# A change to a kernel

A Trainium2 kernel in Tile. Each change is traced through the code before it is run; then its result is given, and at the end why.

## The inputs

From the reference program:

~~~python
D_MODEL = 1024
BATCH = 1
SEQ = 512
DEPTH = 2
CHUNK = 64
EPS = 1e-6
HEAD_DIM = 64
H_A = D_MODEL // (2 * HEAD_DIM)
A_PREV_CHUNKS = 8
MAX_REL_DIST = 256
H_B = D_MODEL // (2 * HEAD_DIM)
H_B_KV = H_B // 4
B_WINDOW = 128
B_PREV_CHUNKS = B_WINDOW // CHUNK
ATTN_PROJ = 3 * H_A * HEAD_DIM + H_B * HEAD_DIM + 2 * H_B_KV * HEAD_DIM
D_INNER = 2 * D_MODEL
SSM_HEAD_DIM = 64
SSM_HEADS = D_INNER // SSM_HEAD_DIM
SSM_GROUPS = 4
SSM_STATE = 128
SSM_CONV = 4
SSD_CHUNK = 64
SSM_CONV_CH = D_INNER + 2 * SSM_GROUPS * SSM_STATE
SSM_PROJ = D_INNER + SSM_CONV_CH + SSM_HEADS
D_FF = ((8 * D_MODEL // 3 + 127) // 128) * 128
FFN_CONV = 3
N_A_LAYERS = DEPTH // 2
N_B_LAYERS = DEPTH - N_A_LAYERS
CONV_WIDTH = 31
DIFF_HEADS = 8
DIFF_HEAD_DIM = 64
DIFF_V_DIM = 2 * DIFF_HEAD_DIM
ROT_DIM = DIFF_HEAD_DIM // 4
ROPE_THETA = 500000.0
Q_BLOCK = 128
MEM_TOKENS = 256
MEM_HEADS = 4
MEM_HEAD_DIM = D_MODEL // MEM_HEADS
FFN_HIDDEN = -(-(8 * D_MODEL) // (3 * 256)) * 256
def setup_inputs(seed=0):
    out = dict(first_inputs(seed))
    for name, value in second_inputs(seed + 1).items():
        if name != "x":
            out[name + "_2"] = value
    return out
def setup_inputs(seed=0):
    import zlib
    import numpy as np
    out = dict(_drawn_inputs(seed))
    spreads = {}
    factors = {'q_norm_a': 7.153,
     'k_norm_a': 7.672,
     'q_norm_b': 5.0,
     'k_norm_b': 4.255,
     'ffn_conv_b': 3.245,
     'norm_mix_2': 5.823,
     'norm_mem_2': 8.0,
     'norm_ffn_2': 4.509,
     'norm_final_2': 25.63,
     'conv_b_pw1_2': 8.0,
     'conv_b_dw_2': 4.812,
     'conv_ln_g_2': 4.957,
     'conv_ln_b_2': 8.0,
     'conv_b_pw2_2': 5.491,
     'kv_norm_2': 6.828,
     'diff_lambda_q1_2': 3.634,
     'diff_lambda_k1_2': 7.067,
     'diff_lambda_k2_2': 7.846,
     'diff_subln_g_2': 170.124,
     'sinks': 64.0}
    for name, (base, spread) in spreads.items():
        noise = np.random.default_rng([zlib.crc32(name.encode()), seed]).standard_normal(out[name].shape)
        drawn = base * np.exp(spread * noise) if base else spread * noise
        out[name] = __import__('jax').numpy.asarray(drawn.astype(out[name].dtype))
    for name, factor in factors.items():
        out[name] = (out[name] * factor).astype(out[name].dtype)
    return out
~~~

## The kernel

This version passes the check below. Parts that the changes do not touch are left out, as marked.

~~~python
import math
from contextlib import ExitStack
import numpy as np
import concourse.bass as bass
import concourse.tile as tile
from concourse import mybir
F32 = mybir.dt.float32
F32R = mybir.dt.float32r
I32 = mybir.dt.int32
AF = mybir.ActivationFunctionType
ALU = mybir.AluOpType
AX = mybir.AxisListType
PSUM = bass.MemoryType.PSUM
P = 128
T = 512
D = 1024
KD = D // P
FF = 2816
KF = FF // P
MT = 256
# ... lines 21 to 45 left out
class WeightStream:
    def __init__(self, k, plan, ahead):
        self.k, self.plan, self.ahead = k, plan, ahead
        self.loaded = 0
        self.split = 0
        self.used = 0
        self.raw, self.ready = {}, {}
    def _load(self, upto):
        k = self.k
        while self.loaded < min(upto, len(self.plan)):
            key, src, kt, n, sp = self.plan[self.loaded]
            raw = k.wpool.tile([P, 1024], F32, tag="raw", name=f"raw{self.loaded}", bufs=k.RAW)
            k.nc.sync.dma_start(out=raw[:, : kt * n].rearrange("p (k n) -> p k n", n=n), in_=src)
            self.raw[self.loaded] = raw
            self.loaded += 1
    def _split(self, upto):
        k = self.k
        while self.split < min(upto, len(self.plan)):
            i = self.split
            key, src, kt, n, sp = self.plan[i]
            raw = self.raw.pop(i)
            m = kt * n
            if sp:
                hi = k.wpool.tile([P, 1024], F32R, tag="whi", name=f"whi{i}", bufs=k.SPL)
                lo = k.wpool.tile([P, 1024], F32R, tag="wlo", name=f"wlo{i}", bufs=k.SPL)
                k.nc.scalar.copy(out=hi[:, :m], in_=raw[:, :m])
                k.nc.vector.tensor_tensor(out=lo[:, :m], in0=raw[:, :m], in1=hi[:, :m].bitcast(F32), op=ALU.subtract)
                v = lambda t: t[:, :m].rearrange("p (k n) -> p k n", n=n)
                self.ready[i] = (v(hi), v(lo))
            else:
                self.ready[i] = (raw[:, :m].rearrange("p (k n) -> p k n", n=n), None)
            self.split += 1
    def get(self, key, ahead=None):
        i = self.used
        assert self.plan[i][0] == key, (self.plan[i][0], key)
        self.used += 1
        ahead = self.ahead if ahead is None else ahead
        self._load(i + 1 + ahead + 1)
        self._split(i + 1 + ahead)
        return self.ready.pop(i)
class K:
# ... lines 87 to 94 stand in the diff
        self.uid = 0
        tp = lambda **kw: ctx.enter_context(tc.tile_pool(**kw))
        self.cpool = tp(name="const", bufs=1)
        self.wpool = tp(name="weights", bufs=1)
        self.xpool = tp(name="resid", bufs=1)
        self.hpool = tp(name="h", bufs=1)
        self.tpool = tp(name="temps", bufs=2)
        self.ps = tp(name="psum", bufs=2, space=PSUM)
        self.acc_tags = ["acc", "tp", "o"]
        self.acc_i = 0
    def name(self, s):
        self.uid += 1
        return f"{s}_{self.uid}"
    def tmp(self, tag, shape=(P, T), dt=F32, bufs=None, pool=None):
        return (pool or self.tpool).tile(list(shape), dt, tag=tag, name=self.name(tag), bufs=bufs or 2)
    def bank(self, tag):
        return self.ps.tile([P, T], F32, tag=tag, name=self.name(tag), bufs=2)
    def acc(self):
        t = self.acc_tags[self.acc_i % len(self.acc_tags)]
        self.acc_i += 1
        return self.bank(t)
    def prm(self, name, i=0, n=1, rows=P):
        o = _OFF[name] + i
        return self.prm_t[:rows, o : o + n]
    def mm(self, out, lhsT, rhs, start, stop):
        self.nc.tensor.matmul(out=out, lhsT=lhsT, rhs=rhs, start=start, stop=stop)
    def tt(self, out, a, b, op, eng=None):
        (eng or self.nc.vector).tensor_tensor(out=out, in0=a, in1=b, op=op)
    def stt(self, out, a, s, b, op0, op1, eng=None):
        (eng or self.nc.vector).scalar_tensor_tensor(out=out, in0=a, scalar=s, in1=b, op0=op0, op1=op1)
    def ts(self, out, a, s1, op0, s2=None, op1=None, eng=None):
        e = eng or self.nc.vector
        if s2 is None:
            e.tensor_scalar(out=out, in0=a, scalar1=s1, scalar2=None, op0=op0)
        else:
            e.tensor_scalar(out=out, in0=a, scalar1=s1, scalar2=s2, op0=op0, op1=op1)
    def act(self, out, a, func, **kw):
        self.nc.scalar.activation(out=out, in_=a, func=func, **kw)
    def split(self, hi, lo, src):
        self.nc.scalar.copy(out=hi, in_=src)
        self.tt(lo, src, hi.bitcast(F32), ALU.subtract)
    def transpose(self, out, in_):
        n = in_.shape[0]
        self.nc.tensor.transpose(out, in_, self.ident[:n, :n])
    def rsqrt(self, out, v, shape, tag, pool=None):
        nc = self.nc
        s = self.tmp("rs_i" + tag, shape, I32, 1, pool)
        t = self.tmp("rs_t" + tag, shape, F32, 1, pool)
        self.ts(s, v.bitcast(I32), 1, ALU.logical_shift_right)
        self.ts(s, s, -1, ALU.mult, 1597463007, ALU.add)
        y = s.bitcast(F32)
        for it in range(3):
            self.stt(t, y, -0.5, y, ALU.mult, ALU.mult)
            self.tt(t, t, v, ALU.mult)
            self.stt(out, t, 1.5, y, ALU.add, ALU.mult)
            y = out
    def block(self, keys, hi, lo, kts, out, first=True, last=True, n=None):
        kk = 0
        tot = len(kts)
        for key in keys:
            whi, wlo = self.ws.get(key)
            for c in range(whi.shape[1]):
                k = kts[kk]
                self.mm(out, whi[:, c, :], hi[k], first and kk == 0, False)
                self.mm(out, whi[:, c, :], lo[k], False, False)
                self.mm(out, wlo[:, c, :], hi[k], False, last and kk == tot - 1)
                kk += 1
        assert kk == tot
    def proj(self, name, j, hi, lo, pt=None):
        pt = self.acc() if pt is None else pt
        self.block([(name, j)], hi, lo, list(range(len(hi))), pt)
        return pt
    def proj2(self, a, b, hi, lo, tags=None, late=1):
        pts = [self.acc() if tags is None else self.bank(tags[i]) for i in range(2)]
        ws = [self.ws.get(a), self.ws.get(b, self.ws.ahead - 1)]
        n = len(hi)
        for ks in (range(n - late), range(n - late, n)):
            for pt, (whi, wlo) in zip(pts, ws):
                for k in ks:
                    self.mm(pt, whi[:, k, :], hi[k], k == 0, False)
                    self.mm(pt, whi[:, k, :], lo[k], False, False)
                    self.mm(pt, wlo[:, k, :], hi[k], False, k == n - 1)
        return pts
    def proj_tok(self, name, half, hi, lo, evac):
        pts = [self.bank(t) for t in ("acc", "acc", "tp", "tp")]
        for c in range(4):
            whi, wlo = self.ws.get((name, half * 4 + c))
            for kc in range(2):
                k = 2 * c + kc
                for t in range(4):
                    sl = slice(t * P, (t + 1) * P)
                    self.mm(pts[t], hi[k][:, sl], whi[:, kc, :], k == 0, False)
                    self.mm(pts[t], hi[k][:, sl], wlo[:, kc, :], False, False)
                    self.mm(pts[t], lo[k][:, sl], whi[:, kc, :], False, k == KD - 1)
        for t in range(4):
            evac(t, pts[t])
    def stats(self, sq):
        pst = self.bank("sc")
        for j in range(4):
            self.mm(pst[:, j : j + 1], sq[:, j * P : (j + 1) * P], self.ones[:, 0:1], True, True)
        return pst
    def rows(self, col, tag="rbc", bufs=2, pool=None):
        pb = self.bank("sc")
        for j in range(4):
            self.mm(pb[:, j * P : (j + 1) * P], col[:, j : j + 1].to_broadcast([P, P]), self.ident, True, True)
        r = self.tmp(tag, bufs=bufs, pool=pool)
        self.nc.scalar.copy(out=r, in_=pb)
        return r
    def rstd_col(self, sq, n, eps):
        pst = self.stats(sq)
        v = self.tmp("v4", (P, 4))
        self.ts(v, pst[:, :4], 1.0 / n, ALU.mult, eps, ALU.add)
        r = self.tmp("r4", (P, 4))
        self.rsqrt(r, v, (P, 4), "4")
        return r
# ... lines 210 to 268 left out
    def attention(self):
        nc, d, tc = self.nc, self.d, self.tc
        ctx = ExitStack()
        with ctx:
# ... lines 273 to 281 left out
            for i, (nm, j) in enumerate(tiles):
# ... lines 283 to 285 left out
                sq = self.tmp("sqt")
# ... lines 287 to 305 left out
            for h in range(8):
                s = mk("strip", bufs=4)
                strips.append(s)
                def fill(h=h, s=s):
# ... lines 310 to 318 left out
            for i, (nm, j) in enumerate(tiles):
                g = {"kb": self.prm("k_norm_b"), "ka": self.prm("k_norm_a"),
                     "qb": gq[:, 1:2], "qa": gq[:, 0:1]}[nm]
                pb = self.bank("sc")
# ... lines 323 to 337 left out
            def info(u):
                kind, j, qt = u
# ... lines 340 to 342 left out
            def s1(u):
                kind, j, qt = u
# ... lines 345 to 351 left out
                for s in range(2):
                    pb = slice(64 * s, 64 * s + 64)
                    self.mm(psc[s][:, :n], q[pb, qt * P : (qt + 1) * P], kk[pb, k0 : k0 + n], True, True)
                for s in range(2):
# ... lines 356 to 358 left out
                    if kind == "a":
                        bias = strips[2 * j + s][0][:, T - n : T]
                        init = 3.0e38
                    else:
                        bias = bst[:, j + 4 * s, 256 - n : 256]
# ... lines 364 to 379 left out
            def s3(u):
                p = st[u][0]
                _, n = info(u)
                pT = self.tmp("att_pT", (P, 2, T), bufs=2, pool=pool)
# ... lines 384 to 392 left out
            ob = {}
            def s4(u):
                kind, j, qt = u
                pT = st.pop(u)[2]
# ... lines 397 to 400 left out
                for c in range(n // P):
                    kt = k0 // P + c
                    for s in range(2):
                        vv = va[:, kt, (2 * j + s) * 64 : (2 * j + s + 1) * 64] if kind == "a" else vb[:, kt, s * 64 : s * 64 + 64]
                        self.mm(o[64 * s : 64 * s + 64, qt * P : (qt + 1) * P], vv, pT[:, s, c * P : (c + 1) * P],
                                c == 0, c == n // P - 1)
                if qt == 3:
                    k = j if kind == "a" else 4 + j
                    tags = (f"qk{9 + j}", f"qk{5 + j}") if kind == "a" else (f"qk{1 + j}", f"olo{j}")
                    self.ohi[k], self.olo[k] = mk(tags[0], dt=F32R), mk(tags[1], dt=F32R)
                    self.split(self.ohi[k], self.olo[k], o)
            self.pipeline(units, [(s1, 0), (s2, 1), (s3, 2), (s4, 3)])
            self.norm_out("attn_out", self.ohi, self.olo, ("norm_ffn", 0))
# ... lines 414 to 425 left out
    def ffn(self, tag, layer, gain, conv):
        nc, tc = self.nc, self.tc
        with tc.tile_pool(name="ffn" + tag, bufs=1, reuse_waits="tile") as pool:
            mk = lambda tag, shape=(P, T), dt=F32, bufs=1: self.tmp(tag, shape, dt, bufs, pool)
# ... lines 430 to 432 left out
            for j in range(KF):
# ... lines 434 to 437 left out
                if conv:
# ... lines 439 to 443 left out
                    self.act(c, g[:, 2:], AF.Identity, scale=w(2), bias=self.prm("ffn_conv_b", layer * KF + j))
                    self.stt(c, g[:, 1 : T + 1], w(1), c, ALU.mult, ALU.add)
                    self.stt(c, g[:, 0:T], w(0), c, ALU.mult, ALU.add)
# ... lines 447 to 450 left out
                if pu is None:
# ... lines 452 to 454 left out
                self.tt(u, u, c, ALU.mult)
                self.split(ahi[j], alo[j], u)
# ... lines 457 to 461 left out
    def merge(self, a, b):
        n, m, j = len(a), len(b), 0
        for i, f in enumerate(a):
            f()
            while j < m and (j + 1) * n <= (i + 1) * m:
                b[j]()
                j += 1
        while j < m:
            b[j]()
            j += 1
    def ssm_dt(self, mk):
        nc = self.nc
        R = (32, T)
        pt = self.acc()
        whi, wlo = self.ws.get(("ssm_dt", 0))
        for k in range(KD):
            self.mm(pt[:32], whi[:, k, :], self.hhi[k], k == 0, False)
            self.mm(pt[:32], whi[:, k, :], self.hlo[k], False, False)
            self.mm(pt[:32], wlo[:, k, :], self.hhi[k], False, k == KD - 1)
        v, e, q, s, r = (mk(n, R) for n in ("y0", "y1", "y2", "y3", "gsq"))
        self.evac(v, pt[:32])
        self.ts(v, v, self.prm("ssm_dt_bias", rows=32), ALU.add)
        self.stt(e, v, -1.0, v, ALU.mult, ALU.min)
        self.act(e, e, AF.Exp)
        self.ts(q, e, 2.0, ALU.add)
        nc.vector.reciprocal(out=r, in_=q)
        self.tt(q, e, r, ALU.mult)
        self.tt(r, q, q, ALU.mult)
        self.ts(s, r, 1.0 / 13, ALU.mult)
        for c in (11, 9, 7, 5, 3):
            self.stt(s, s, 1.0 / c, r, ALU.add, ALU.mult)
        self.stt(s, s, 1.0, q, ALU.add, ALU.mult)
        self.ts(v, v, 0.0, ALU.max)
        dt = e
        self.stt(dt, s, 2.0, v, ALU.mult, ALU.add)
        na = mk("na", (32, 1))
        self.act(na, self.prm("ssm_a_log", rows=32), AF.Exp)
        self.ts(v, dt, na, ALU.mult, -1.0, ALU.mult)
        acs = mk("dt_acs", R)
        for c in range(4):
            sl = slice(c * P, (c + 1) * P)
            nc.vector.tensor_tensor_scan(out=acs[:, sl], data0=self.ones[:32, :], data1=v[:, sl], initial=0.0,
                                         op0=ALU.mult, op1=ALU.add)
        w = q
        for c in range(4):
            sl = slice(c * P, (c + 1) * P)
            self.ts(w[:, sl], acs[:, sl], acs[:, (c + 1) * P - 1 : (c + 1) * P], ALU.subtract)
        self.act(w, w, AF.Exp, scale=-1.0)
        self.tt(w, w, dt, ALU.mult)
        el = mk("dt_el", (32, 4))
        self.act(el, acs.rearrange("p (c l) -> p c l", l=P)[:, :, P - 1], AF.Exp)
        eld = mk("dt_eld", (32, 4, 32))
        self.tt(eld, self.ident[:32, :32].unsqueeze(1).to_broadcast([32, 4, 32]),
                el.unsqueeze(2).to_broadcast([32, 4, 32]), ALU.mult)
        self.acs_hi, self.acs_lo = mk("acs_hi", R, F32R), mk("acs_lo", R, F32R)
        self.split(self.acs_hi, self.acs_lo, acs)
        def tail():
            pt = self.bank("tp")
            for i, t in enumerate((acs, dt, w)):
                for c in range(4):
                    o = (i * 4 + c) * 32
# ... lines 523 to 530 stand in the diff
        with tc.tile_pool(name="ssm", bufs=1, reuse_waits="tile") as pool:
            mk = lambda tag, shape=(P, T), dt=F32, bufs=1: self.tmp(tag, shape, dt, bufs, pool)
            hi, lo = self.hhi, self.hlo
            xs, bt, ct = {}, {}, {}
            def conv_tile(i, store, key, tag, pt=None):
                def f(pt=pt):
                    pt = self.proj("ssm_xbc", i, hi, lo) if pt is None else pt
                    g = mk("cpad", (P, T + 3), bufs=2)
                    nc.vector.memset(g[:, 0:3], 0.0)
                    self.evac(g[:, 3:], pt)
                    w = lambda t: self.prm("ssm_conv_w", t * 24 + i)
                    c = mk(tag, bufs=2)
                    self.act(c, g[:, 3:], AF.Identity, scale=w(3), bias=self.prm("ssm_conv_b", i))
                    for t in (2, 1, 0):
                        self.stt(c, g[:, t : t + T], w(t), c, ALU.mult, ALU.add)
# ... lines 546 to 560 left out
            def out_chunk(g, c):
                def f():
                    whi, wlo = self.ws.get(("ssm_out", 4 * g + c))
                    yh, yl = yn[g]
                    for b in range(2):
                        pt = self.acc()
                        for k in range(4):
                            self.mm(pt, whi[:, 4 * b + k, :], yh[k], k == 0, False)
                            self.mm(pt, whi[:, 4 * b + k, :], yl[k], False, False)
                            self.mm(pt, wlo[:, 4 * b + k, :], yh[k], False, k == 3)
                        n = 2 * c + b
                        if g < 3:
                            self.tt(self.x[n], self.x[n], pt, ALU.add)
# ... lines 574 to 576 left out
            def ssd(g):
# ... lines 578 to 580 left out
                def u0():
                    pt = self.bank("tp")
# ... lines 583 to 585 left out
                    nc.scalar.copy(out=btok, in_=pt)
                    pc = self.bank("tp")
                    for c in range(4):
                        sl = slice(c * P, (c + 1) * P)
                        self.mm(pc[:, sl], B[:, sl], C[:, sl], True, True)
                    cb = mk("cbm")
                    self.tt(cb.rearrange("p (c l) -> p c l", l=P), pc.rearrange("p (c l) -> p c l", l=P),
                            self.tri.unsqueeze(1).to_broadcast([P, 4, P]), ALU.mult)
                    st["btok"], st["cb"] = btok, cb
                def chunk(c):
                    def f():
                        pt = self.bank("tp")
                        for j in range(4):
                            self.transpose(pt[:, j * P : (j + 1) * P], xs[(g, j)][:, c * P : (c + 1) * P])
                        v3 = lambda t: t.rearrange("p (h e) -> p h e", e=64)
                        bc = lambda t: t[:, c, 8 * g : 8 * g + 8].unsqueeze(2).to_broadcast([P, 8, 64])
                        xd = mk(f"xd{c}")
                        self.tt(v3(xd), v3(pt), bc(self.dt_tok), ALU.mult)
                        st["xd", c] = xd
                        if c < 3:
                            xw = mk("xw", bufs=2)
                            self.tt(v3(xw), v3(pt), bc(self.w_tok), ALU.mult)
                            st["xw", c] = xw
                    return f
                def state(c):
                    def f():
                        pt = self.bank("tp")
                        self.mm(pt, st["btok"][:, c * P : (c + 1) * P], st["xw", c], True, True)
                        s = mk(f"s{c}")
                        if c == 0:
                            nc.scalar.copy(out=s, in_=pt)
                        else:
                            v3 = lambda t: t.rearrange("p (h e) -> p h e", e=64)
                            self.tt(v3(s), v3(st["s", c - 1]),
                                    self.el_bc[:, c, 8 * g : 8 * g + 8].unsqueeze(2).to_broadcast([P, 8, 64]), ALU.mult)
                            self.tt(s, s, pt, ALU.add)
                        st["s", c] = s
                    return f
                u.append(u0)
                for c in range(4):
                    u.append(chunk(c))
                    if 1 <= c < 4:
                        u.append(state(c - 1))
                def head_a(e):
                    def f():
                        h = 8 * g + e
                        pb = self.bank("sc")
                        sel = self.identr[:32, h : h + 1].to_broadcast([32, P])
# ... lines 634 to 646 stand in the diff
                def pair_b(j):
                    def f():
                        py = self.bank("o")
                        hs = [(e, slice(64 * (e % 2), 64 * (e % 2) + 64), slice(64 * e, 64 * e + 64)) for e in (2 * j, 2 * j + 1)]
                        for c in range(4):
                            sl = slice(c * P, (c + 1) * P)
                            for e, rows, ec in hs:
                                self.mm(py[rows, sl], st["xd", c][:, ec], st["m", e][:, sl], True, c == 0)
                            if c > 0:
                                for e, rows, ec in hs:
                                    self.mm(py[rows, sl], st["s", c - 1][:, ec], st["ce", e][:, (c - 1) * P : c * P], False, True)
                        y = mk(f"y{j}")
                        self.stt(y, xs[(g, j)], self.prm("ssm_d", 4 * g + j), py, ALU.mult, ALU.add)
                        self.tt(y, y, zs[(g, j)], ALU.mult)
                        yt[(g, j)] = y
                        if j == 0:
                            st["sq"] = mk("gsq")
                            self.act(st["sq"], y, AF.Square)
                        else:
                            s = self.tmp("sqt")
                            self.act(s, y, AF.Square)
                            self.tt(st["sq"], st["sq"], s, ALU.add)
# ... lines 669 to 677 left out
                def norm():
                    rb = self.rows(self.rstd_col(st["sq"], 512, 1e-6), tag="rbg", bufs=1, pool=pool)
                    yh = [mk(f"yh{j}", dt=F32R) for j in range(4)]
                    yl = [mk(f"yl{j}", dt=F32R) for j in range(4)]
                    for j in range(4):
                        y = yt[(g, j)]
                        self.stt(y, y, self.prm("ssm_norm", 4 * g + j), rb, ALU.mult, ALU.mult)
                        self.split(yh[j], yl[j], y)
# ... lines 686 to 688 left out
            pb, pc = self.proj2(("ssm_xbc", 16), ("ssm_xbc", 20), hi, lo)
            tail = self.ssm_dt(mk)
            first = group_proj(0)
            first[0](pb)
# ... lines 693 to 696 left out
            for g in range(4):
                fill = [z_tile(g, j) for j in range(4)]
                if g < 3:
                    fill += group_proj(g + 1)
                if g > 0:
                    fill += [out_chunk(g - 1, c) for c in range(4)]
                late = fill[-self.LATE :] if g == 3 else []
                fill[0]()
                self.merge(ssd(g), fill[1 : len(fill) - len(late)])
# ... lines 706 to 710 left out
    def mem_kv(self, layer, pool, spill=False):
        nc, d = self.nc, self.d
        if not spill:
            self.mT = self.tmp("memT", (P, KD, MT), F32, 1, pool)
            nc.sync.dma_start(out=self.mT, in_=d["memT"].rearrange("k p m -> p k m"))
        else:
            dram = self.ctx.enter_context(self.tc.tile_pool(name="dram", bufs=1, space=bass.MemoryType.DRAM))
            self.kv_dram = [dram.tile([P, KD, MT], F32, name="k1"), dram.tile([P, 2, D], F32, name="v1")]
        mT = self.mT
        if spill:
            kT = v = None
        else:
# ... lines 723 to 741 stand in the diff
            def part(c):
                def f():
                    w, _ = self.ws.get((f"mem_v{layer}", 4 * h + c))
                    if c == 0:
                        st["p"] = [self.acc(), self.acc()]
                    for kc in range(2):
                        k = 2 * c + kc
                        for t in range(2):
                            self.mm(st["p"][t], mT[:, k, t * P : (t + 1) * P], w[:, kc, :], k == 0, k == KD - 1)
# ... lines 751 to 757 stand in the diff
    def conformer(self, fill):
        nc, tc = self.nc, self.tc
        with tc.tile_pool(name="conf", bufs=1, reuse_waits="tile") as pool:
            mk = lambda tag, shape=(P, T), dt=F32, bufs=1: self.tmp(tag, shape, dt, bufs, pool)
            hi, lo = self.hhi, self.hlo
            us, cv = [], []
            for j in range(KD):
                if j == 0:
                    pg, pa = self.proj2(("pw1_gate", 0), ("pw1_a", 0), hi, lo)
                else:
                    pg, pa = self.proj("pw1_gate", j, hi, lo), None
                sg = mk("sg", bufs=2)
                self.evac(sg, pg)
                self.act(sg, sg, AF.Sigmoid, bias=self.prm("b_pw1", KD + j))
                if pa is None:
# ... lines 773 to 777 left out
                self.stt(u[:, 30:], a, self.prm("b_pw1", j), sg, ALU.add, ALU.mult)
                us.append(u)
            for j in range(KD):
                c = mk(f"cv{j}")
                self.act(c, us[j][:, 30:], AF.Identity, scale=self.prm("w_dw", 30 * KD + j), bias=self.prm("b_dw", j))
                cv.append(c)
            def tap(j, t):
                w = self.prm("w_dw", t * KD + j)
                if j in self.POOL_CONV:
                    m = mk("tap", bufs=8)
                    self.act(m, us[j][:, t : t + T], AF.Copy, scale=w)
                    self.tt(cv[j], cv[j], m, ALU.add, eng=nc.gpsimd)
# ... lines 790 to 800 stand in the diff
            self.tt(s1, cv[order[0]], cv[order[1]], ALU.add)
            for j in order[2:]:
                self.tt(s1, s1, cv[j], ALU.add)
            pst = self.stats(s1)
            mu = self.tmp("mu4", (P, 4))
            self.ts(mu, pst[:, :4], 1.0 / D, ALU.mult)
            mub = self.rows(mu, tag="mub", bufs=1, pool=pool)
            for j in range(KD):
                self.tt(cv[j], cv[j], mub, ALU.subtract)
                if j == 0:
                    self.act(s1, cv[j], AF.Square)
                else:
                    q = self.tmp("sqt")
                    self.act(q, cv[j], AF.Square)
                    self.tt(s1, s1, q, ALU.add)
            rb = self.rows(self.rstd_col(s1, D, 1e-5), tag="rbg", bufs=1, pool=pool)
            self.new_h()
            for j in range(KD):
                self.tt(cv[j], cv[j], rb, ALU.mult)
                self.act(cv[j], cv[j], AF.Silu, scale=self.prm("ln_g", j), bias=self.prm("ln_b", j))
                self.split(self.hhi[j], self.hlo[j], cv[j])
            yhi, ylo = self.hhi, self.hlo
            for f in fill[self.FILL_LN :]:
                f()
            for j in range(KD):
                pt = self.proj("pw2", j, yhi, ylo)
                self.stt(self.x[j], pt, self.prm("b_pw2", j), self.x[j], ALU.add, ALU.add)
# ... lines 828 to 832 left out
    def mem(self, layer, kT, v):
        nc, tc = self.nc, self.tc
        with tc.tile_pool(name=f"mem{layer}", bufs=1, reuse_waits="tile") as pool:
            mk = lambda tag, shape=(P, T), dt=F32, bufs=1: self.tmp(tag, shape, dt, bufs, pool)
# ... lines 837 to 843 left out
            q, st, ob, kv = {}, {}, {}, {}
            qs = mk("qs", (P, 4))
            self.ts(qs, self.rcol, 0.0625, ALU.mult)
            def halves(tag, src):
                t = [mk(tag + w, src.shape, F32R, 2) for w in ("hi", "lo")]
                self.split(*t, src)
                return t
            ohi = [mk(f"ohi{k}", dt=F32R) for k in range(8)]
            olo = [mk(f"olo{k}", dt=F32R) for k in range(8)]
            def s1(u):
                kind, h, i = u
                if kind == "q":
# ... lines 856 to 858 left out
                    pt = st["q"][j] if j < 2 else self.proj(f"mem_q{layer}", j, hi, lo, self.bank("o" if j < 4 else "acc"))
                    q[j] = mk("qhi", dt=F32R, bufs=4), mk("qlo", dt=F32R, bufs=4)
                    self.split(*q[j], pt)
                    if i == 0:
                        kv["k", h] = halves("k", kT[:, 2 * h : 2 * h + 2, :])
# ... lines 864 to 866 left out
                psc = self.bank("sc")
                khi, klo = kv["k", h]
                for a in range(2):
                    sl = slice((2 * i + a) * P, (2 * i + a + 1) * P)
                    o = psc[:, a * MT : (a + 1) * MT]
                    for kk in range(2):
                        qhi, qlo = q[2 * h + kk]
                        self.mm(o, qhi[:, sl], khi[:, kk, :], kk == 0, False)
                        self.mm(o, qhi[:, sl], klo[:, kk, :], False, False)
                        self.mm(o, qlo[:, sl], khi[:, kk, :], False, kk == 1)
                nm = self.tmp("att_m2", (P, 2), bufs=4)
                nc.vector.tensor_reduce(out=nm, in_=psc.rearrange("p (a n) -> p a n", a=2), axis=AX.X, op=ALU.max, negate=True)
                self.tt(nm, nm, qs[:, 2 * i : 2 * i + 2], ALU.mult)
                p = mk("p", bufs=2)
                z = self.tmp("att_z2", (P, 2), bufs=4)
                for a in range(2):
                    sl = slice(a * MT, (a + 1) * MT)
                    self.act(p[:, sl], psc[:, sl], AF.Exp, scale=qs[:, 2 * i + a : 2 * i + a + 1], bias=nm[:, a : a + 1],
                             accum_out=z[:, a : a + 1])
                st[u] = [p, z]
            def s2(u):
# ... lines 888 to 890 left out
                r = self.tmp("att_r2", (P, 2), bufs=4)
                nc.vector.reciprocal(out=r, in_=z)
                for a in range(2):
                    sl = slice(a * MT, (a + 1) * MT)
                    self.ts(p[:, sl], p[:, sl], r[:, a : a + 1], ALU.mult)
            def s3(u):
# ... lines 897 to 899 left out
                pt = self.bank("tp")
                for kt in range(2):
                    for a in range(2):
                        o = kt * MT + a * P
                        self.transpose(pt[:, o : o + P], p[:, a * MT + kt * P : a * MT + (kt + 1) * P])
                pT = mk("pThi", dt=F32R, bufs=2), mk("pTlo", dt=F32R, bufs=2)
                self.split(*pT, pt)
                st[u] = pT
            def s4(u):
# ... lines 909 to 911 left out
                phi, plo = st.pop(u)
                vhi, vlo = kv["v", h]
                if i == 0:
                    ob[h] = [self.bank("o"), self.bank("o")]
                for b in range(2):
                    o = ob[h][b][:, i * MT : (i + 1) * MT]
                    for kt in range(2):
                        vs, ks = slice(b * P, (b + 1) * P), slice(kt * MT, (kt + 1) * MT)
                        self.mm(o, vhi[:, kt, vs], phi[:, ks], kt == 0, False)
                        self.mm(o, vhi[:, kt, vs], plo[:, ks], False, False)
                        self.mm(o, vlo[:, kt, vs], phi[:, ks], False, kt == 1)
                if i == 1:
                    for b in range(2):
                        self.split(ohi[2 * h + b], olo[2 * h + b], ob[h][b])
            self.pipeline(units, [(s1, 0), (s2, 1), (s3, 2), (s4, 3)])
# ... lines 927 to 933 stand in the diff
        self.ts(a, n, self.invf, ALU.mult)
        big = 12582912.0
        two_pi = 2.0 * math.pi
        c1 = 6.28125
        c2 = round((two_pi - c1) * 2.0**21) / 2.0**21
        c3 = two_pi - c1 - c2
        self.ts(n, a, 1.0 / two_pi, ALU.mult, big, ALU.add)
        self.ts(n, n, big, ALU.subtract)
        self.stt(r, n, -c1, a, ALU.mult, ALU.add)
        self.stt(r, n, -c2, r, ALU.mult, ALU.add)
        self.stt(r, n, -c3, r, ALU.mult, ALU.add)
        lim = 3.1415925
        cos, sin = mk("rp_cos"), mk("rp_sin")
        self.ts(a, r, lim, ALU.min, -lim, ALU.max)
        self.act(sin, a, AF.Sin)
        self.ts(sin, sin, self.sign, ALU.mult)
        self.ts(r, r, math.pi / 2, ALU.add)
        self.ts(n, r, math.pi, ALU.is_gt, two_pi, ALU.mult)
        self.tt(r, r, n, ALU.subtract)
        self.ts(r, r, lim, ALU.min, -lim, ALU.max)
        self.act(cos, r, AF.Sin)
        return cos, sin
    def diff(self, load):
        nc, tc = self.nc, self.tc
        with tc.tile_pool(name="diff", bufs=1, reuse_waits="tile") as pool:
            mk = lambda tag, shape=(P, T), dt=F32, bufs=1: self.tmp(tag, shape, dt, bufs, pool)
            cos, sin = self.rope(mk)
            self.tt(cos, cos, self.rbc, ALU.mult)
            self.tt(sin, sin, self.rbc, ALU.mult)
            sinq = mk("sinq")
            self.ts(sinq, sin, 0.125, ALU.mult)
            mask = list(range(8, 16)) + list(range(8)) + list(range(16, 32))
            def turn(out, pt, f, eng=None):
                raw, sw = mk("rp_n"), mk("rp_r")
                nc.scalar.copy(out=raw, in_=pt)
                nc.vector.stream_shuffle(sw, raw, mask)
                self.stt(out, pt, f, cos, ALU.mult, ALU.mult)
                if eng is None:
                    self.stt(sw, sw, f, sin, ALU.mult, ALU.mult)
                else:
                    self.tt(sw, sw, sinq, ALU.mult, eng=eng)
                self.tt(out, out, sw, ALU.add, eng=eng)
            lm = mk("lam", (P, 8))
            pr = mk("lamp", (P, 64))
            for i in range(2):
                nc.vector.tensor_tensor_reduce(out=pr, in0=self.prm("lam", 128 * i, 64), in1=self.prm("lam", 128 * i + 64, 64),
                                               scale=1.0, scalar=0.0, op0=ALU.mult, op1=ALU.add, accum_out=lm[:, i : i + 1])
            self.act(lm[:, 2:4], lm[:, 0:2], AF.Exp)
            self.tt(lm[:, 4:5], lm[:, 3:4], lm[:, 2:3], ALU.subtract)
            self.ts(lm[:, 5:6], lm[:, 4:5], LAMBDA_INIT, ALU.subtract)
            nlam = lm[:, 5:6]
            self.ts(lm[:, 6:7], self.prm("subln"), 1.0 - LAMBDA_INIT, ALU.mult)
            gsub = lm[:, 6:7]
            hi, lo = self.hhi, self.hlo
            kT = [mk(f"k{j}") for j in range(8)]
            first = self.proj2(("diff_k", 0), ("diff_k", 1), hi, lo)
            for j in range(8):
                turn(kT[j], first[j] if j < 2 else self.proj("diff_k", j, hi, lo), 1.0)
            v = mk("v", (P, 4, D))
            for h in range(2):
                self.proj_tok("diff_v", h, hi, lo,
                              lambda t, p: self.act(v[:, t, h * T : (h + 1) * T], p, AF.Copy, scale=self.rcol[:, t : t + 1]))
            self.new_h()
            for k in range(KD):
                self.h_tile(k, ("norm_mix_2", KD + k))
            hi, lo = self.hhi, self.hlo
            units = []
            for j in range(8):
                if j == 0:
                    units.append(("q", 0, 0))
# ... lines 1004 to 1010 stand in the diff
                if kind == "q":
                    pt = self.bank("acc")
                    self.proj("diff_q", j, hi, lo, pt)
                    q[j] = mk("q", bufs=3)
                    turn(q[j], pt, 0.125)
                    return
                n = (qt + 1) * P
                st[u] = []
                z = self.tmp("att_z2", (P, 2), bufs=4)
                for c in range(2):
                    pb = slice(64 * c, 64 * c + 64)
                    psc = self.bank("sc")
                    self.mm(psc[:, :n], q[j][pb, qt * P : (qt + 1) * P], kT[j][pb, :n], True, True)
                    sc = mk("sc", bufs=2)
                    nm = self.tmp("att_m", (P, 1), bufs=4)
                    nc.vector.tensor_tensor_reduce(out=sc[:, :n], in0=psc[:, :n], in1=self.dmask[:, T - n :], scale=-1.0,
                                                   scalar=3.0e38, op0=ALU.add, op1=ALU.min, accum_out=nm)
                    p = mk("p", bufs=4)
                    self.act(p[:, :n], sc[:, :n], AF.Exp, scale=-1.0, bias=nm, accum_out=z[:, c : c + 1])
                    st[u].append(p)
                st[u].append(z)
            def s2(u):
# ... lines 1033 to 1036 left out
                r = self.tmp("att_r2", (P, 2), bufs=4)
                nc.vector.reciprocal(out=r, in_=z)
                self.tt(r[:, 1:2], r[:, 1:2], nlam, ALU.mult)
                self.act(p0[:, :n], p0[:, :n], AF.Copy, scale=r[:, 0:1])
                self.stt(p0[:, :n], p1[:, :n], r[:, 1:2], p0[:, :n], ALU.mult, ALU.add)
            def s3(u):
                if u[0] == "q":
                    return
                n = (u[2] + 1) * P
                p = st[u][0]
                pt = self.bank("tp")
                for c in range(0, n, P):
                    self.transpose(pt[:, c : c + P], p[:, c : c + P])
                pT = mk("pT", bufs=2)
                nc.scalar.copy(out=pT[:, :n], in_=pt[:, :n])
                st[u] = pT
            def s4(u):
                kind, j, qt = u
                if kind == "q":
                    return
# ... lines 1057 to 1081 stand in the diff
    def final(self):
        for k in range(KD):
            eng = self.nc.gpsimd if k in (1, 4, 6) else self.nc.vector
            self.tt(self.x[k], self.x[k], self.rbc, ALU.mult, eng=eng)
            (self.nc.sync if k % 2 else self.nc.scalar).dma_start(out=self.out[k], in_=self.x[k])
    def dump(self):
        for k in range(KD):
            self.nc.sync.dma_start(out=self.out[k], in_=self.x[k])
    def weights_plan(self):
        d, plan = self.d, []
        def blk(name, arr, js, keys=None, split=True):
            a = d[arr]
            for i, j in enumerate(js):
                plan.append(((name, i if keys is None else keys[i]), a[j], a.shape[2], a.shape[3], split))
# ... lines 1096 to 1098 left out
        def ffn(tag, g, u, dn):
# ... lines 1100 to 1102 left out
            for j in range(KD):
                for c, (k0, k1) in enumerate(((0, 8), (8, 16), (16, 22))):
# ... lines 1105 to 1122 left out
        def memkv(l):
            blk(f"mem_k{l}", f"mem_k{l}", range(8), split=False)
            blk(f"mem_v{l}", f"mem_v{l}", range(8), split=False)
# ... lines 1126 to 1139 left out
    def run(self):
# ... lines 1141 to 1154 left out
        with self.tc.tile_pool(name="kv0", bufs=1, reuse_waits="tile") as kv:
            kT, v, fill = self.mem_kv(0, kv)
            _, _, fill1 = self.mem_kv(1, kv, True)
            self.conformer(fill + fill1)
            if self.stop == 5:
                return self.dump()
            self.mem(0, kT, v)
# ... lines 1162 to 1166 left out
        with self.tc.tile_pool(name="kv1", bufs=1, reuse_waits="tile") as kv:
            kT = self.tmp("memK", (P, KD, MT), F32, 1, kv)
            v = self.tmp("memV", (P, 2, D), F32, 1, kv)
            def load():
                self.nc.sync.dma_start(out=kT, in_=self.kv_dram[0])
                self.nc.sync.dma_start(out=v, in_=self.kv_dram[1])
# ... lines 1173 to 1175 left out
            self.mem(1, kT, v)
# ... lines 1177 to 1188 left out
def _blk(w, n=P):
    w = np.asarray(w)
    k, m = w.shape
    return np.ascontiguousarray(w.reshape(k // P, P, m // n, n).transpose(2, 1, 0, 3))
def _mov(w):
    w = np.asarray(w)
    k, m = w.shape
    return np.ascontiguousarray(w.reshape(k // 256, 2, P, m // 512, 512).transpose(3, 0, 2, 1, 4)).reshape(-1, P, 2, 512)
def _constants():
    c = np.zeros((P, NCST), np.float32)
    p = np.arange(P)
    def put(name, a):
        c[:, _COFF[name] : _COFF[name] + a.shape[1]] = a
# ... lines 1202 to 1292 left out
~~~

## The check

Each version is built for the chip and then run in the instruction-level simulator with its race detector on. The run must end, and the outputs must be finite and agree with the reference within bounds. A version can fail by a data race, a semaphore race, a deadlock, NaN or inf, wrong values, a read of memory that it has not written, or a refusal by the build. The simulator fills memory that was never written with NaN and refuses most reads of bytes that still belong to an earlier tile. Tile gives a tile its slot at its first write; tiles of one tag take their slots in the order in which the code first writes them, while other ready work may be reordered; a deadlock over slots is found when the kernel is built.

## Change 1, to the kernel above

~~~diff
--- before.py
+++ after.py
@@ -87,8 +87,12 @@
     RAW = 3
     SPL = 3
     FILL_LN = 24
+    FILL_STEP = 2.8
+    FILL_OFF = 35
+    FILL_LEAD = 8
     LATE = 2
-    POOL_CONV = (0, 3)
+    SEG_ACT = (0, 1, 2, 3)
+    POOL_CONV = (0, 3, 6)
     def __init__(self, ctx, tc, d, out, stop=None):
         self.ctx, self.tc, self.nc, self.d, self.out = ctx, tc, tc.nc, d, out
         self.stop = stop
@@ -523,8 +527,10 @@
                     self.transpose(pt[:, o : o + 32], t[:, c * P : (c + 1) * P])
             self.mm(pt[:, 384:512], self.ones[:32, :], eld.rearrange("p a b -> p (a b)"), True, True)
             tok = mk("dt_tok", (P, 4, 4, 32))
-            nc.scalar.copy(out=tok.rearrange("p a b c -> p (a b c)"), in_=pt)
-            self.acs_tok, self.dt_tok, self.w_tok, self.el_bc = (tok[:, i] for i in range(4))
+            flat = tok.rearrange("p a b c -> p (a b c)")
+            self.act(flat[:, :P], pt[:, :P], AF.Copy, scale=-1.0)
+            nc.scalar.copy(out=flat[:, P:], in_=pt[:, P:])
+            self.nacs_tok, self.dt_tok, self.w_tok, self.el_bc = (tok[:, i] for i in range(4))
         return tail
     def ssm(self):
         nc, d, tc = self.nc, self.d, self.tc
@@ -634,13 +640,19 @@
                         self.mm(pb, sel, self.acs_hi, True, False)
                         self.mm(pb, sel, self.acs_lo, False, True)
                         m = mk("seg", bufs=3)
+                        ce = mk("ce", (P, 384), bufs=3)
+                        self.act(ce, pb[:, P:], AF.Exp)
                         for c in range(4):
                             sl = slice(c * P, (c + 1) * P)
-                            self.ts(m[:, sl], pb[:, sl], self.acs_tok[:, c, h : h + 1], ALU.subtract, 0.0, ALU.min)
-                        ce = mk("ce", (P, 384), bufs=3)
-                        self.act(ce, pb[:, P:], AF.Exp)
-                        self.act(m, m, AF.Exp)
-                        self.tt(m, m, st["cb"], ALU.mult)
+                            if e % 4 in self.SEG_ACT:
+                                self.act(m[:, sl], pb[:, sl], AF.Exp, bias=self.nacs_tok[:, c, h : h + 1])
+                            else:
+                                self.ts(m[:, sl], pb[:, sl], self.nacs_tok[:, c, h : h + 1], ALU.add, 0.0, ALU.min)
+                        if e % 4 in self.SEG_ACT:
+                            self.stt(m, m, 1.0, st["cb"], ALU.min, ALU.mult)
+                        else:
+                            self.act(m, m, AF.Exp)
+                            self.tt(m, m, st["cb"], ALU.mult)
                         self.tt(ce, ce, C[:, P:], ALU.mult, eng=nc.gpsimd)
                         st["m", e], st["ce", e] = m, ce
                     return f
@@ -723,19 +735,19 @@
             kT = self.tmp("memK", (P, KD, MT), F32, 1, pool)
             v = self.tmp("memV", (P, 2, D), F32, 1, pool)
         def put(dst, dram, pt):
-            if not spill:
-                nc.scalar.copy(out=dst, in_=pt)
-            else:
-                t = self.tmp("kvout", pt.shape, F32, 2, pool)
-                nc.scalar.copy(out=t, in_=pt)
-                nc.scalar.dma_start(out=dram, in_=t)
+            if spill:
+                dst = self.tmp("kvout", pt.shape, F32, 2, pool)
+            i = nc.scalar.copy(out=dst, in_=pt)
+            if spill:
+                nc.scalar.dma_start(out=dram, in_=dst)
+            return i
         def kblock(j):
             def f():
                 w, _ = self.ws.get((f"mem_k{layer}", j))
                 pt = self.acc()
                 for k in range(KD):
                     self.mm(pt[:, :MT], w[:, k, :], mT[:, k, :], k == 0, k == KD - 1)
-                put(None if spill else kT[:, j, :], self.kv_dram[0][:, j, :] if spill else None, pt[:, :MT])
+                return put(None if spill else kT[:, j, :], self.kv_dram[0][:, j, :] if spill else None, pt[:, :MT])
             return f
         def vhalf(h):
             st = {}
@@ -751,7 +763,8 @@
                     if c == 3:
                         for t in range(2):
                             sl = slice(h * T, (h + 1) * T)
-                            put(None if spill else v[:, t, sl], self.kv_dram[1][:, t, sl] if spill else None, st["p"][t])
+                            i = put(None if spill else v[:, t, sl], self.kv_dram[1][:, t, sl] if spill else None, st["p"][t])
+                        return i
                 return f
             return [part(c) for c in range(4)]
         return kT, v, [kblock(j) for j in range(KD)] + vhalf(0) + vhalf(1)
@@ -790,11 +803,24 @@
                 else:
                     self.stt(cv[j], us[j][:, t : t + T], w, cv[j], ALU.mult, ALU.add)
             rest = [j for j in range(KD) if j not in self.POOL_CONV]
-            for js in [self.POOL_CONV] + [rest[i : i + 2] for i in range(0, len(rest), 2)]:
+            for js in [rest[i : i + 2] for i in range(0, len(rest), 2)]:
                 for t in range(30):
                     for j in js:
                         tap(j, t)
-            for f in fill[: self.FILL_LN]:
+            taps = [(j, t) for t in range(30) for j in self.POOL_CONV[:2]]
+            taps += [(j, t) for j in self.POOL_CONV[2:] for t in range(30)]
+            n, at = 0, {}
+            for i, (j, t) in enumerate(taps):
+                prev = at.pop(i, None)
+                if prev is None:
+                    tap(j, t)
+                else:
+                    with tc.issue_after(prev.ins):
+                        tap(j, t)
+                while n < self.FILL_LN and n * self.FILL_STEP <= i - self.FILL_OFF:
+                    at[i + self.FILL_LEAD] = fill[n]()
+                    n += 1
+            for f in fill[n : self.FILL_LN]:
                 f()
             s1 = mk("s1")
             order = [j for j in range(KD) if j not in self.POOL_CONV] + list(self.POOL_CONV)
@@ -927,7 +953,7 @@
             self.norm_out(f"mem_o{layer}", ohi, olo, ("norm_ffn_2", layer), 2)
     def rope(self, mk):
         nc, d = self.nc, self.d
-        pi = mk("osq", dt=I32)
+        pi = mk("sinq", dt=I32)
         nc.sync.dma_start(out=pi, in_=d["pos"].broadcast_to([P, T]))
         a, n, r = mk("orb"), mk("rp_n"), mk("rp_r")
         nc.vector.tensor_copy(out=n, in_=pi)
@@ -1004,7 +1030,7 @@
                 if j < 7:
                     units.append(("q", j + 1, 0))
                 units += [("s", j, qt) for qt in range(4)]
-            q, st, ob = {}, {}, {}
+            q, st, ob, ss, rc = {}, {}, {}, {}, {}
             ohi, olo = [], []
             def s1(u):
                 kind, j, qt = u
@@ -1057,25 +1083,29 @@
                 pT = st.pop(u)
                 if qt == 0:
                     ob[j] = self.bank("o")
+                    ss[j] = mk("oss", (P, 4), bufs=2)
+                o = ob[j][:, qt * P : (qt + 1) * P]
                 for kt in range(qt + 1):
-                    self.mm(ob[j][:, qt * P : (qt + 1) * P], v[:, kt, j * P : (j + 1) * P], pT[:, kt * P : (kt + 1) * P],
-                            kt == 0, kt == qt)
-                if qt == 3:
-                    sq = mk("osq")
-                    self.act(sq, ob[j], AF.Square)
-                    st["sq", j] = sq
+                    self.mm(o, pT[:, kt * P : (kt + 1) * P], v[:, kt, j * P : (j + 1) * P], kt == 0, kt == qt)
+                self.act(mk("osq", (P, P), bufs=2), o, AF.Square, accum_out=ss[j][:, qt : qt + 1])
             def s5(u):
                 if u[0] == "s" and u[2] == 3:
-                    st["rc", u[1]] = self.rstd_col(st["sq", u[1]], P, 1e-5)
+                    self.ts(ss[u[1]], ss[u[1]], 1.0 / P, ALU.mult, 1e-5, ALU.add)
+                    rc[u[1]] = mk("orc", (P, 4), bufs=2)
+                    self.rsqrt(rc[u[1]], ss[u[1]], (P, 4), "4")
             def s6(u):
                 if u[0] == "s" and u[2] == 3:
                     j = u[1]
-                    rb = self.rows(st["rc", j], tag="orb", bufs=1, pool=pool)
-                    o = mk("osq")
-                    self.stt(o, ob[j], gsub, rb, ALU.mult, ALU.mult)
+                    o = mk("orb")
+                    v3 = lambda t: t.rearrange("p (q d) -> p q d", q=4)
+                    self.tt(v3(o), v3(ob[j]), rc[j].rearrange("p (q d) -> p q d", d=1).to_broadcast([P, 4, P]), ALU.mult)
+                    pt = self.bank("tp")
+                    for c in range(0, T, P):
+                        self.transpose(pt[:, c : c + P], o[:, c : c + P])
                     ohi.append(mk(f"k{j}", dt=F32R))
                     olo.append(mk(f"olo{j}", dt=F32R))
-                    self.split(ohi[j], olo[j], o)
+                    self.act(ohi[j], pt, AF.Copy, scale=gsub)
+                    self.stt(olo[j], pt, gsub, ohi[j].bitcast(F32), ALU.mult, ALU.subtract)
             self.pipeline(units, [(s1, 0), (s2, 1), (s3, 2), (s4, 3), (s5, 4), (s6, 5)])
             load()
             self.norm_out("diff_o", ohi, olo, ("norm_mem_2", 1))
~~~

### Trace

1. Hunks in order.
 - Constants: adds `FILL_STEP`, `FILL_OFF`, `FILL_LEAD` and `SEG_ACT`; `POOL_CONV` grows to (0, 3, 6).
 - `tail` in `ssm_dt`: the first 128 columns of `dt_tok` are stored negated as `nacs_tok`.
 - `head_a`: the exponent moves onto ScalarE with a bias and the clamp comes after it; tags "seg" and "ce".
 - `put`, `kblock`, `part`: return the copy instruction.
 - `conformer`: GpSimd taps are interleaved with fill work under `issue_after`; tag "tap", PSUM tags acc/tp/o.
 - `rope`: `pi` moves from tag "osq" to "sinq".
 - `diff` s4 to s6: token-major output, tags "oss", "osq", "orc", "orb", and a "tp" bank in place of "sc" ones.

2. `tail`. Column offset is `o = (i * 4 + c) * 32`. For i=0, c=0..3 this gives 0, 32, 64, 96, so `acs` fills columns 0..127 and `flat[:, :P]` is exactly that part. dt fills 128..255, w 256..383, and the matmul fills 384..511; `flat[:, P:]` copies these. `tok[:, 0]` therefore holds -acs with shape (P, 4, 32). The only printed reader of the old name was the replaced line in `head_a`. Left-out lines cannot be inspected for another.

3. `head_a`, values. Does the sign hold? Old: pb - acs, min 0, exp. New: `bias=self.nacs_tok[:, c, h : h + 1]`, so exp(pb - acs), then min with 1.0. Since min(exp(a), 1) = exp(min(a, 0)), the results match up to rounding. `e % 4 in self.SEG_ACT` is true for e=0..7, so the else branch never runs. The four c trips write columns 0..127 through 384..511 of `m`, so the whole tile is written before `stt` reads it. The bias is a [128,1] pointer, which the Trainium skill's ScalarE page allows; the `stt` has two SBUF tensors and an immediate.

4. `head_a`, overflow. acs is a running sum of non-positive terms over 128 tokens, so above the diagonal pb - acs is positive. Can exp reach +inf there? At pb - acs above about 88 it does. The size depends on `ssm_a_log` and `ssm_dt_bias`, whose draws are not printed. If it happens, `self.stt(m, m, 1.0, st["cb"], ALU.min, ALU.mult)` takes min(inf, 1) = 1, and `cb` is zero there through `self.tri`, so the product is 0, not NaN. No inf reaches the output. Whether an inf in the intermediate `m` alone counts is not shown; this stays open as a possible failure.

5. `head_a`, slots. `ce` is now first written before `m`; they are different tags with three buffers each. `pb` has only ScalarE readers now. Both tiles end in `st["m", e]` and `st["ce", e]`, and `pair_b` consumes them as before.

6. `put`. With spill, `dst` becomes the "kvout" tile, the copy writes it, and the DMA reads it: the same accesses as before. Without spill the copy goes to kT or v. `part` returns `i` only for c == 3 and None otherwise.

7. `conformer` loop. `rest` = [1, 2, 4, 5, 7], giving pairs (1,2), (4,5) and (7); POOL columns 0, 3, 6 come from `taps`: 60 entries alternating 0 and 3, then 30 for 6, 90 in all. Every j gets 30 taps, and the initial `AF.Identity` with tap 30 exists for all eight. Fill trips: n=0 at i=35, n=1 at i=38 (2.8 <= 3), n=2 at i=41. At i=89 the bound is 54, so n=19 (53.2) is the last, at i=89. `fill[n : self.FILL_LN]` then runs 20..23, and `fill[self.FILL_LN :]` the rest later. Each fill runs once, in order, so the `assert` in `ws.get` sees the plan order it saw before, because no tap fetches weights.

8. `at` keys. At most one fill per i since 2.8 > 1, so no key is overwritten. i=35 sets 43; i=38 sets 46. Keys past 89 are never popped. A None from `part` gives a plain tap. `prev.ins` needs the object returned by `nc.scalar.copy` to carry `ins`; its class is not printed.

9. Could the `issue_after` edge close a cycle? It holds the tap's ScalarE activation behind a copy issued eight taps earlier. That copy needs matmuls, a raw weight slot and an acc bank. Those are released by earlier matmuls and evacuations. For the spill, "kvout" is released by a DMA issued on the same ScalarE queue earlier. None of them needs the later tap. "tap" with eight slots is written in code order, and each is freed by the GpSimd add of an earlier tap. The edge points backward in the code and nothing that the copy needs waits for the held tap, so no cycle forms.

10. GpSimd adds: `cv[j]` and `m` are SBUF tiles, so no PSUM reaches that engine. Consecutive adds on one `cv[j]` use the same partitions per core. The later `tt` chain into `s1` reads `cv[6]` on VectorE; Tile tracks that dependency.

11. `rope`. `pi` (P, T) I32 takes the single "sinq" slot; its reader is `tensor_copy(out=n, in_=pi)`. `sinq = mk("sinq")` is first written after `rope` returns, and nothing reads `pi` again. Same bytes, so the slot passes over cleanly.

12. `diff` s4. Stationary `pT[:, kt*P...]` is [keys, queries], moving `v[:, kt, j*P...]` is [keys, d]; the result is [queries, d] at columns qt*128. For qt=0 there is one matmul, start and stop; for qt=3, four. Each qt's `start` clears the bank's bits but not data, per the Trainium skill's PSUM page, and the earlier groups are already closed, so their values survive. The square reads `o` and writes sums to column qt of "oss"; all four columns are written by qt=3. The next qt's matmul shares the bank with that ScalarE read. Tile orders same-bank pairs of two engines.

13. s5. `ss` is scaled by 1/128 plus 1e-5 in place, and `rsqrt` reads it into "orc". Sums run over d, the 128 values of a token, which is what the former ones-matmul over partitions gave for P. "oss" of j+1 takes the other slot, and j's is released after s5.

14. s6. `rc[j]` as [P, 4, 1] broadcasts over d: per-token scaling in token-major layout, with one PSUM input. `o` in "orb" replaces rope's `a`, whose last reader was the sin activation. Transposing block c puts [d, tokens] at columns c, the old layout, so `gsub`, one value per d, fits the partitions. `olo` = pt*gsub - ohi has one PSUM tensor. `ohi` takes slot `k{j}` after the last s1 of j read `kT[j]`.

15. Banks. "o" has two: ob[j] lives from s4 at qt=0 until s6, two stages after the last s4. ob[j+1] uses the other. ob[j+2] starts a full head later. "tp" is shared by s3 and s6; s3's bank is freed by its `scalar.copy`, and s6's by ScalarE and VectorE reads that need only `gsub`, a free output slot and, on VectorE, the `ohi[j]` that the ScalarE one writes. No wait loops back. Space falls: two 512-byte "osq" tiles replace one of 2048 bytes, and "oss" and "orc" are tiny.

16. Weighing. No certain fault was met. The riskiest new access is the unclamped exponent in `head_a`; the `stt` with `ALU.min` then the zero of `cb` closes it for the result, leaving only a strict check on intermediates. The return object's `ins` is a lesser doubt. The forecast is a pass.

Verdict before the run: it passes the check (chance of passing: 77 in 100).

### Result

The version produced NaN or inf.

~~~text
NonfiniteError: dt.float32@sc_822_5635_set:[[512, 128], [1, 128]]_acted has 1733 nonfinite elements, 10.577392578125%
~~~

## Trying a fix

Step 4 found it. `sc_822_5635_set` is a 128 by 128 slice of the "sc" bank `pb`; "acted" matches `AF.Exp` with `nacs_tok`, whose output has 1733 inf among 16384. Masking after `ALU.min` is too late: the exponent must be clamped before `AF.Exp`.

~~~diff
--- before.py
+++ after.py
@@ -646,12 +646,11 @@
                             sl = slice(c * P, (c + 1) * P)
                             if e % 4 in self.SEG_ACT:
-                                self.act(m[:, sl], pb[:, sl], AF.Exp, bias=self.nacs_tok[:, c, h : h + 1])
+                                self.act(m[:, sl], pb[:, sl], AF.Identity, bias=self.nacs_tok[:, c, h : h + 1])
                             else:
                                 self.ts(m[:, sl], pb[:, sl], self.nacs_tok[:, c, h : h + 1], ALU.add, 0.0, ALU.min)
                         if e % 4 in self.SEG_ACT:
-                            self.stt(m, m, 1.0, st["cb"], ALU.min, ALU.mult)
-                        else:
-                            self.act(m, m, AF.Exp)
-                            self.tt(m, m, st["cb"], ALU.mult)
+                            self.ts(m, m, 0.0, ALU.min)
+                        self.act(m, m, AF.Exp)
+                        self.tt(m, m, st["cb"], ALU.mult)
                         self.tt(ce, ce, C[:, P:], ALU.mult, eng=nc.gpsimd)
                         st["m", e], st["ce", e] = m, ce
~~~

`AF.Identity` still takes the subtraction to ScalarE and writes all 512 columns of `m`. One `ts` clamps them to at most 0, so `AF.Exp` gives at most 1 and the values match the first kernel. No tile or slot is added, and `pb` keeps only ScalarE readers. The remaining risk is a second fault, in the `issue_after` taps or the reworked `diff` stages, which this stop hid. Chance of passing: 86 in 100.

The patched version passed the check.

The run confirms the cure: with the clamp ahead of `AF.Exp`, the nonfinite stop is gone and no second fault shows; the patched version was not run on a chip. ScalarE keeps the subtraction. Given up are the exponential fused with the bias and the clamp fused with the `cb` product: each head gains one more ScalarE activation, since four `AF.Identity` and one whole-tile `AF.Exp` replace four `AF.Exp` on `m`, and one in-place `ts`. No hunk was tested alone.

## Why change 1 failed

The check lists NaN or inf as a failure beside asking for finite outputs, so an intermediate result counts. Before the change, `ALU.subtract, 0.0, ALU.min` kept every argument of `AF.Exp` at or below zero, masked positions included. On a chip, an inf clamped to 1.0 would equal what the old order gave, so probably only the checker objects. The patch then only quiets the check: up to rounding, the kernel would give the same results on a chip without it.

The trace in hindsight. Step 4 found the place: "At pb - acs above about 88 it does." It then left open "Whether an inf in the intermediate `m` alone counts", and step 16 weighed that as a leftover doubt and forecast a pass. The clamp in the removed `self.ts` line, placed before exp, showed that positive arguments were expected.

Step 4 also says "above the diagonal". With the token of the bias on partitions and that of `pb` on columns, the positive half has column less than partition, so it lies below.

Step 8's doubt about `prev.ins` is no fault: the patched version keeps that code and passes.

To carry over. When a clamp moves from before an exponential to after it, bound the exponential's argument over every element, masked ones included. Where the check forbids inf on the way, a later min or mask does not excuse an overflow.
